# A change to a kernel

A Trainium2 kernel in raw Bass. Each change is traced through the code before it is run; then its result is given, and at the end why.

## The inputs

From the reference program:

~~~python
D_MODEL = 1024
BATCH = 1
SEQ = 512
DEPTH = 1
CHUNK = 64
MIX_WIDTH = D_MODEL
LRU_WIDTH = MIX_WIDTH // 2
ATT_WIDTH = MIX_WIDTH - LRU_WIDTH
LRU_BLOCKS = 8
LRU_BLOCK_W = LRU_WIDTH // LRU_BLOCKS
CONV_W = 4
LRU_C = 8.0
ATT_HEADS = 8
ATT_HEAD_DIM = ATT_WIDTH // ATT_HEADS
Q_BLOCK = 128
D_FF = -(-8 * D_MODEL // (3 * 256)) * 256
IN_COLS = 2 * LRU_WIDTH + 3 * ATT_WIDTH
EPS = 1e-6
GRID_W = 64
HEAD_DIM = 64
NA_HEADS = 8
NA_KH_MAX = 8
NA_KW = 16
NA_QBLK = 16
NA_BAND = 2 * NA_KW
NA_W = NA_HEADS * HEAD_DIM
GQA_HEADS = 8
GQA_KV_HEADS = 2
GQA_QBLK = 128
ROPE_THETA = 10000.0
GQA_Q_W = GQA_HEADS * HEAD_DIM
GQA_KV_W = GQA_KV_HEADS * HEAD_DIM
MEM_TOKENS = 256
MEM_HEADS = 4
MEM_HEAD_DIM = 128
MEM_W = MEM_HEADS * MEM_HEAD_DIM
N_BRANCH = 3
BRANCH_WIDTH = 512
GATE_W = N_BRANCH * D_MODEL
IN_W = 3 * NA_W + GQA_Q_W + 2 * GQA_KV_W + MEM_W + GATE_W
N_EXPERTS = 16
EC_CAPACITY_FACTOR = 2
D_FF_EXPERT = 1024
LN_EPS = 1e-5
RMS_EPS = 1e-6
NEG_INF = -1e30
def setup_inputs(seed=0):
    out = dict(first_inputs(seed))
    for name, value in second_inputs(seed + 1).items():
        if name != "x":
            out[name + "_2"] = value
    return out
def setup_inputs(seed=0):
    import zlib
    import numpy as np
    out = dict(_drawn_inputs(seed))
    spreads = {}
    factors = {'b_rg': 8.0,
     'b_ig': 8.0,
     'b_gate_2': 8.0,
     'na_rpb_2': 28.167,
     'gqa_q_gain_2': 8.0,
     'gqa_k_gain_2': 8.0,
     'ln2_b_2': 2.751}
    for name, (base, spread) in spreads.items():
        noise = np.random.default_rng([zlib.crc32(name.encode()), seed]).standard_normal(out[name].shape)
        drawn = base * np.exp(spread * noise) if base else spread * noise
        out[name] = __import__('jax').numpy.asarray(drawn.astype(out[name].dtype))
    for name, factor in factors.items():
        out[name] = (out[name] * factor).astype(out[name].dtype)
    return out
~~~

## The kernel

This version passes the check below. Parts that the changes do not touch are left out, as marked.

~~~python
from contextlib import ExitStack
import numpy as np
import concourse.bass as bass
from concourse import mybir
P = 128
S = 512
D = 1024
KT = D // P
TT = S // P
UC = 256
DFF = 2816
E = 16
CAP = 64
DFE = 1024
M = 256
QE = 4
# ... lines 17 to 21 left out
ALPHA = 2.0 ** 0.25
# ... lines 23 to 33 left out
V_GMIX, V_GFFN, V_CW, V_CB, V_BRG, V_BIG, V_LAM, V_GLRU, V_GATT, V_BG, V_GQ = 0, 8, 16, 32, 36, 40, 44, 48, 52, 56, 80
V_N = 80 + 128
V_GFIN = V_N
class Step:
    def __init__(self, kind, counts, after=None, kw=None, dst=None, src=None,
                 u=None, w=None, c0=0, K=KT, mode=None, evac=None, nt=S, row0=0, who=(), r0=0,
                 dh=None, dl=None, nf=0, T=TT, k0=0, cols=UC, scale=None, perm=False, f32=False, const=1.0, n0=0,
                 d=0, grow=None, rows=None,
                 att=None, h=0, half=0, n=0, hs=(), qt=(), nkt=(), a=None):
        self.kind, self.counts, self.after, self.kw, self.dst, self.src = kind, counts, after, kw, dst, src
        self.u, self.w, self.c0, self.K, self.mode, self.evac = u, w, c0, K, mode, evac
        self.nt, self.row0, self.who, self.r0 = nt, row0, who, r0
        self.dh, self.dl, self.nf, self.T, self.scale = dh, dl, nf, T, scale
        self.perm, self.f32, self.const, self.n0 = perm, f32, const, n0
        self.d, self.grow, self.rows = d, grow, rows
        self.k0, self.cols = k0, cols
        self.att, self.h, self.half, self.n, self.qt, self.nkt, self.a = att, h, half, n, qt, nkt, a
        self.hs = hs
        self.c = self.o = None
def number(plan):
    at = {}
    for st in plan:
        st.at = dict(at)
        for s, n in st.counts.items():
            at[s] = at.get(s, 0) + n
        st.end = dict(at)
    return at
def build(nc, x, w_in, w_out, w_ffn_in, w_ffn_out, mem, w_in2, w_memkv, w_branch, w_out2, w_router,
          w_gu, w_down, w_rg, w_ig, rows, rpb, vecs, consts, out):
    ctx = ExitStack()
    base = (nc.sbuf_base + 63) // 64 * 64
    def at(name, kb, shape, dt=F32):
        return nc.alloc_sbuf_tensor_at(name, shape, dt, offset=base + int(kb * 1024), align_bytes=32)
    def sem(name):
        return ctx.enter_context(nc.semaphore(name))
    XH = at("XH", 0, [P, KT, S], F32R)
    XL = at("XL", 16, [P, KT, S], F32R)
    YSQ = at("YSQ", 24, [P, 4, S])
    X2T = at("X2T", 0, [P, KT, S])
    WH = at("WH", 32, [P, 2, KT * UC], F32R)
    WL = at("WL", 48, [P, 2, KT * UC], F32R)
    AH = at("AH", 64, [P, KT, S], F32R)
    AL = at("AL", 80, [P, KT, S], F32R)
    XN = at("XN", 64, [P, TT, D])
# ... lines 78 to 95 left out
    GQT = at("GQT", 88, [P, TT, 512])
# ... lines 97 to 99 left out
    RAW = at("RAW", R0, [P, 2, KT * UC])
# ... lines 101 to 119 left out
    LNC = at("LNC", 180.9375, [P, 2, KT])
# ... lines 121 to 150 left out
    YHM = at("YHM", 40, [P, D], F32R)
# ... lines 152 to 172 left out
    ps = [ctx.enter_context(nc.psum_tensor(f"bank{i}", [P, 512], F32)) for i in range(8)]
    LIN, SB, TR, PV = ps[0:3], ps[3:5], ps[5:7], ps[7]
    TXB = [TR[0], TR[1], SB[0], SB[1]]
# ... lines 176 to 178 left out
    TX8 = [TR[0], TR[1], SB[0], SB[1], LIN[1], LIN[2], LIN[0], TR[0]]
# ... lines 180 to 183 left out
    names = """w_hi w_lo res evA evD act_hi act_lo tx_ps tx_hi tx_lo ms sd rc nrm conv gmm sig ysm w0_hi w0_lo
# ... lines 185 to 192 left out
    win_rpb = nc.dram_tensor("win_rpb", (16, 120, 48), F32, kind="Internal").ap()
    win_in = sem("win_in")
    rows2_in = sem("rows2_in")
    wr_in = sem("wr_in")
    lnc_in = sem("lnc_in")
    gfin_in = sem("gfin_in")
    late_in = sem("late_in")
    def wait(e, name, values, less=0):
        v = values.get(name, 0) - less
        if v > 0:
            e.wait_ge(s[name], v)
    plan = []
    units, results, txs = [], [], []
    narrow = []
    lin_of, prev_of = [], []
    def add(kind, counts, **kw):
        st = Step(kind, counts, **kw)
# ... lines 210 to 221 stand in the diff
            else:
                sh.append("act" if (r + len(units)) % 2 else "dve")
        counts = dict(w_hi=1, w_lo=1, res=nres, evA=sh.count("act"), evD=sh.count("dve"))
        if evac == "ffn":
            counts.update(act_hi=1, act_lo=1)
        if split:
            counts.update(res=split, evA=sh[:split].count("act"), evD=sh[:split].count("dve"))
        st = add("unit", counts, u=len(units), w=w, c0=c0, K=K, mode=mode, evac=evac, dst=dst, src=src,
                 nt=nt, row0=row0, who=sh, r0=len(results), k0=k0, cols=512 if mode == "wide" else UC, kw=kw)
        units.append(st)
        take_banks(st)
        st.now = range(split or nres)
        return st
    def rest(st, now=None):
        now = now or range(len(st.now), len(st.who))
        sh = [st.who[r] for r in now]
        more = add("rest", dict(res=len(sh), evA=sh.count("act"), evD=sh.count("dve")), a=st)
        more.now = now
        return more
    def in_two(*args, first=1, **kw):
        made = []
        return [lambda: made.append(unit(*args, split=first, **kw)), lambda: rest(made[0])]
    def in_parts(*args, parts, **kw):
        made = []
        def part(i):
            return lambda: rest(made[0], range(i, i + 1)) if i else made.append(unit(*args, split=1, **kw))
        return [part(i) for i in range(parts)]
    def take_banks(st):
        for r in range(len(st.who)):
            b = (len(results) if not lin_of else lin_of[-1] + 1) % (2 if narrow else 3)
            prev_of.append(max((i for i, c in enumerate(lin_of) if c == b), default=None))
            lin_of.append(b)
            results.append((st, r))
    def tx(src, dh, dl, nf, T, scale=None, perm=False, f32=False, const=1.0, **kw):
        st = add("tx", dict(tx_ps=nf, tx_hi=nf, tx_lo=0 if f32 else nf), src=src, dh=dh, dl=dl, nf=nf,
                 T=T, scale=scale, perm=perm, f32=f32, const=const, n0=len(txs), kw=kw)
        txs.extend([st] * nf)
        return st
# ... lines 260 to 266 stand in the diff
        return add("rms", dict(sd=TT, rc=TT, nrm=TT), src=src, dst=dst, d=d, grow=grow, kw=kw)
    atts = []
    def attention(kind, heads, halves, fill, after):
        n = heads * halves
        mine = []
        narrow.append(True)
        def s_step(i):
            h, half = divmod(i, halves)
            if kind == "stick":
                half = halves - 1 - half
            a = add("S", dict(qk=2), att=kind, h=h, half=half, n=len(atts), after=after(i), r0=len(results))
            a.counts.update(dict(e_ab=2) if kind == "stick" else dict(mx=2))
            if kind != "mem":
                a.hs, a.qt = [2 * h, 2 * h + 1], [half, half]
            else:
                a.hs, a.qt = [h, h], [2 * half, 2 * half + 1]
            a.nkt = [half + 1] * 2 if kind == "stick" else [4, 4] if kind == "gqa" else [2, 2]
            a.keyed = keyed[i // 8] if kind == "stick" else nak0 if kind == "na" and i < 8 else a.after
# ... lines 285 to 292 left out
        def fill_step(i):
            for f in fill.get(i, ()):
# ... lines 295 to 309 left out
    win, win2 = w_in[0], w_in2[0]
    def memk(j):
        return lambda: unit(w_memkv[0], UC * j, KT, "F", "copy", dst=lambda r: MKT[:, 2 * j + r, :], src="m", nt=M)
    def memv(j):
        return lambda: unit(w_memkv[0], 512 + UC * j, KT, "T", "copy", dst=lambda r: MV[:, :, UC * j:UC * j + UC],
                            src="m", nt=M)
    rms(X, XN, D, ready=x_in)
    tx(XN, XH, XL, KT, TT, scale=V_GMIX, feeds="x", by_token=True)
    for j in range(2):
        unit(win, UC * j, KT, "F", "copy", dst=lambda r, j=j: LX[:, 2 * j + r, 3:])
        if j == 0:
            lxu = plan[-1]
            tx(MEMT[:, :, 0:4 * P], MH[:, 0:4, :], ML[:, 0:4, :], 4, 2, landed=(mem_in, 16), feeds="m")
            add("conv", dict(conv=1), after=lxu, half=0)
            add("lprep", dict(lexp=1, lgl=1))
    add("conv", dict(conv=1), after=plan[-1], half=1)
    tx(MEMT[:, :, 4 * P:8 * P], MH[:, 4:8, :], ML[:, 4:8, :], 4, 2, landed=(mem_in, 16), feeds="m")
    def lg(j):
        return unit(win, 512 + UC * j, KT, "F", "copy", dst=lambda r: LG[:, 2 * j + r, :])
# ... lines 329 to 334 left out
    def made(args, kw, now):
        return unit(*args, **kw) if now else (args, kw)
    def queries(j, now=True):
        return made((win, 1024 + UC * j, KT, "F", "scaled"), dict(dst=lambda r: QT[:, 2 * j + r, :], scale=0.125), now)
    def keys(j, now=True):
        return made((win, 1536 + UC * j, KT, "F", "copy"), dict(dst=lambda r: KTT[:, 2 * j + r, :]), now)
    def vals(j, now=True):
        return made((win, 2048 + UC * j, KT, "T", "copy"),
                    dict(dst=lambda r: VT[:, 2 * r:2 * r + 2, UC * j:UC * j + UC]), now)
    qkv, keyed = [], []
    add("ahead", {}, u=len(units) + 1)
    add("lroot", dict(lsq=2, lin=1), after=lgu)
# ... lines 347 to 352 left out
    def norm_sum():
        st = add("lnorm", dict(res=1, evA=1, lrs=1), after=qkv[1], who=["act"], r0=len(results))
        take_banks(st)
    def out_half(j, h, unit=unit, **kw):
        return unit(w_out[0], 512 * j, 4, "wide", "accX", src=("xl", "ya")[h], row0=512 * h, part=h, **kw)
    def halves(part):
        return in_two(*part[0], **part[1])
    q1, k1, v1 = (halves(f(1, False)) for f in (queries, keys, vals))
    fill = {0: [q1[0]], 1: [q1[1]], 2: [k1[0]], 3: [lambda: keyed.append(k1[1]())], 4: [v1[0]],
            5: [lambda: qkv.append(v1[1]())],
            6: [lambda: add("lsquare", dict(ysq=1), after=qkv[1]), lambda: add("lsum", dict(ysm=1)), memk(0)],
            7: [lambda: add("lsplit", dict(yhi=4, ylo=4), after=qkv[1])], 8: [memk(1), norm_sum],
            **dict(zip((9, 10, 12, 13, 14, 15, 16, 17),
                       ([f] for j in range(2) for f in out_half(j, 0, in_parts, parts=TT))))}
    stick_last = attention("stick", 4, 4, fill, lambda i: qkv[i // 8])
    add("asum", dict(ass=1, asq=1, arc=1, rat=1), after=stick_last)
    add("gains", {})
    for j in range(2):
# ... lines 371 to 377 stand in the diff
        for k0 in (0, 4):
            for j in range(2):
                last = f0 + k0 + 4 >= 22 and j == 1
                made = unit(w_ffn_out[0], 512 * j, min(4, nf - k0), "wide", "accX", src="a", k0=k0,
                            row0=P * (f0 + k0), later=max(0, nf - k0 - 4), split=2 * last, lows_later=last)
                if last:
                    add("ahead", {}, u=len(units))
# ... lines 385 to 391 stand in the diff
        return (win2, 512 + UC * j, KT, "F", evac), dict(dst=lambda r: KTT[:, 2 * j + r, :], scale=1.0)
    def nav(j):
        return (win2, 1024 + UC * j, KT, "T", "copy"), dict(dst=lambda r: VN[:, 2 * r:2 * r + 2, UC * j:UC * j + UC])
    def gqm(j):
        return (win2, 2304 + UC * j, KT, "F", "scaled"), dict(dst=lambda r: QM[:, 2 * j + r, :], scale=float(P) ** -0.5)
    def gate_home(g, j):
        return MG[:, 2 * j:2 * j + 2, :] if g == 0 else GT[(2 * g + j // 2 - 2) % 3][:, j % 2, :, :]
    def gate(g, j):
        return (win2, 2816 + D * g + UC * j, KT, "F", "gate"), dict(g=g, j=j)
    def branch(g, j):
        return (w_branch[0, g], UC * j, 4, "F", "branch"), dict(src=f"y{g}", g=g, j=j)
    def whole(part):
        args, kw = part
        return unit(*args, **kw)
    def pieces_of(*parts):
        return [f for args, kw in parts for f in in_two(*args, **kw)]
    bands = []
# ... lines 409 to 415 stand in the diff
            bias = add("bias", {})
    kvu = [unit(win2, 2048, KT, "T", "copy", dst=lambda r: KVT[:, 2 * r:2 * r + 2, :], split=1)]
    def rope_tile(t):
        add("rope", dict(rope=1, rxn=1, rope_p=1), half=t, after=kvu[t // 2])
    rope_tile(0)
    kvu.append(rest(kvu[0]))
    naq0 = pieces_of(naq(0))
    naq0[0]()
    rope_tile(1)
    naq0[1]()
    add("ahead", {}, u=len(units) + 1)
    nak0 = pieces_of(nak(0, "scaled"))
    nak0[0]()
    rope_tile(2)
    nak0 = nak0[1]()
    add("ahead", {}, u=len(units) + 1)
    rope_tile(3)
    narrow.append(True)
# ... lines 434 to 445 left out
    tx(GQT, QG, None, 4, TT, f32=True, const=0.125, loose=True)
    gqm_parts[0]()
    gq = tx(KVT, KG, None, 2, TT, f32=True, twice=True, loose=True)
    gqm_parts[1]()
    small = pieces_of(gqm(1), branch(0, 0), gate(1, 2), branch(0, 1), gate(1, 3), branch(0, 2), gate(2, 0),
                      branch(0, 3), gate(2, 1))
    gl = attention("gqa", 4, 4, {i: [f] for i, f in enumerate(small)}, lambda i: gq)
    b0_last = units[-1]
    small = pieces_of(branch(1, 0), branch(1, 1), gate(2, 2), branch(1, 2), branch(1, 3), gate(2, 3))
# ... lines 455 to 458 left out
    for j in range(4):
        whole(branch(2, j))
# ... lines 461 to 470 left out
    for k0 in (0, 4):
        for j in range(2):
            unit(w_out2[0], 512 * j, 4, "wide", "accX" if k0 else "mixX", k0=k0, row0=P * k0,
                 later=KT - k0 - 4)
    last_mix = plan[-1]
    ln1 = add("ln", dict(ms=TT, sd=TT, rc=TT - 1, t1A=TT - 1, t1D=1), after=plan[-1])
# ... lines 477 to 480 left out
    for st, r in results:
# ... lines 482 to 486 left out
    for st in txs:
# ... lines 488 to 490 left out
    SRC = {"x": (XH, XL), "xl": (XH[:, 0:4], XL[:, 0:4]), "ya": (YAH, YAL), "m": (MH, ML), "a": (AH, AL), "y0": (YH2, YL2), "y1": (YH3, YL3),
           "y2": (YH2, YL2)}
    def bank_free(e, st, n):
        if prev_of[n] is not None:
            evacuated(e, prev_of[n])
        if lin_of[n] == 2:
# ... lines 497 to 512 left out
    def pieces(a, b):
        bank = TR[b][:, :].rearrange("p (k q) -> p k q", k=2)
        if a.nkt[0] >= 2 * b + 2:
            return [(PT[:, 2 * b:2 * b + 2, :], bank)]
        return [(PT[:, 2 * b, :], bank[:, 0, :])]
# ... lines 518 to 526 left out
    def evacuated(e, n):
        a, d = res_shares[n]
        if a:
            e.wait_ge(s["evA"], a)
        if d:
            e.wait_ge(s["evD"], d)
    def score_bank_free(e, a, j):
        for n in range(a.r0 - 1, -1, -1):
            if ps[lin_of[n]] is score_bank(a, j):
                evacuated(e, n)
                break
        q = score_prev[2 * a.n + j]
        if q is not None:
            b = atts[q // 2]
            name = {"stick": "e_ab", "na": "mx"}.get(b.att)
            if name:
                e.wait_ge(s[name], b.at.get(name, 0) + q % 2 + 1)
            else:
                e.wait_ge(s["p"], q + 1)
    def shaped(st, bank):
        if st.mode == "F":
            return bank[:, :st.nt]
        if st.mode == "wide":
            return bank[:, :]
        return bank[:, :].rearrange("p (t c) -> p t c", t=2)
    def features(a):
        if a.att == "stick":
            q = slice(a.qt[0] * P, a.qt[0] * P + P)
            return PV[:, 0:P], YAH[:, a.h, q], YAL[:, a.h, q]
        hi, lo = (YH3, YL3) if a.att == "gqa" else (YH2, YL2)
        if a.att == "mem":
            q = slice(2 * a.half * P, 2 * a.half * P + 2 * P)
            return PV[:, 0:2 * P], hi[:, a.h, q], lo[:, a.h, q]
        if a.att == "gqa":
            q = slice(a.half * P, a.half * P + P)
            return PV[:, 0:P], hi[:, a.h, q], lo[:, a.h, q]
        hi, lo = (v[:, a.h, :].rearrange("p (r b c) -> p b c r", r=8, b=4)[:, a.half] for v in (hi, lo))
        return PV[:, 0:P].rearrange("p (c r) -> p c r", c=16), hi, lo
# ... lines 565 to 568 left out
    def rotate(engine, link, t, two, i, factors, op):
# ... lines 570 to 574 left out
        q = GQT[:, t, :].rearrange("p (h c) -> p h c", h=8)
# ... lines 576 to 585 left out
    GU = [LIN[0], LIN[1], LIN[2], PV]
    YB = [[LIN[2], PV] if g % 2 else SB for g in range(E // 2 - 2)] + [[LIN[2], PV], LIN[0:2]]
# ... lines 588 to 596 left out
    def ring_place(n):
        return place_of.get(n)
# ... lines 599 to 601 left out
    LAST = E // 2 - 1
# ... lines 603 to 695 left out
    def experts_act(act, chain):
# ... lines 697 to 701 left out
        for k in range(0, KT, 2):
            act.wait_ge(s["xt_ps"], k + 1)
            A(X2T[:, k, :], TX8[k][:, :], ACT.Identity, scale=LNC[:, 0, k:k + 1],
              bias=LNC[:, 1, k:k + 1]).then_inc(s["xtA"], 1)
        act.wait_ge(s["lgp"], 1)
        A(LGP[:, :], PV[:, :], ACT.Copy).then_inc(s["lgc"], 1)
# ... lines 708 to 719 left out
        A(LTR[:, :], CST[:, C_LT:C_LT + P], ACT.Identity, scale=-1.0,
          bias=CST[:, C_ONE:C_ONE + 1]).then_inc(s["rtok"], 1)
        A(ONR[:, :], ones, ACT.Copy).then_inc(s["rtok"], 1)
        def outputs(g):
# ... lines 724 to 726 left out
            dst = Y7 if g == LAST else YHM
            for h in range(2):
                if g == LAST:
                    act.wait_ge(row_half, h + 1)
                A(dst[:, 512 * h:512 * h + 512], YB[g][h][:, :], ACT.Copy, scale=GCOL[:, g:g + 1]).then_inc(yh, 1)
        def residual_rows(q):
            act.wait_ge(row1_ps, q + 1)
            A(LN1R[:, q // 2, 512 * (q % 2):512 * (q % 2) + 512], LIN[q % 2][:, :], ACT.Copy,
              scale=ALPHA).then_inc(spread1, 1)
# ... lines 736 to 742 left out
        def scaled(n):
            act.wait_ge(fct, n + 1)
            rows = X[:, n, :] if n < TT else ROW6[:, :]
            A(rows, rows, ACT.Copy, scale=ST[:, S_REC[n]:S_REC[n] + 1]).then_inc(s["ftn"], 1)
        def tokens(p, batches):
            for d in (2 * j + i for j in batches for i in range(2)):
                act.wait_ge(gth, KT * p + d + 1)
                bank = SB[d % 2][:, 0:QE * CAP]
                A(XS[p % 2][:, d, :, :], bank.rearrange("p (e c) -> p e c", e=QE), ACT.Identity,
                  scale=LNC[:, 0, d:d + 1], bias=LNC[:, 1, d:d + 1]).then_inc(xsc, 1)
# ... lines 753 to 758 left out
        def hidden(g):
            for i in range(2):
                act.wait_ge(tp, 2 * g + i + 1)
                bank = (LIN if g == LAST else TR)[i]
                A(HT[:, g % 2, 4 * i:4 * i + 4, :], bank[:, :].rearrange("p (f s) -> p f s", s=P),
# ... lines 764 to 804 left out
    def experts_dve(dve, chain):
        V, link = nc.vector, chain.link
# ... lines 807 to 811 left out
        lg = LIN[0][:, 0:TT * E].rearrange("p (t e) -> p t e", e=E)
# ... lines 813 to 835 left out
        least = LIN[1][:, 0:E].unsqueeze(1).to_broadcast([P, TT, E])
# ... lines 837 to 839 left out
        link(V.tensor_tensor(CSUM[:, :, :, :], LIN[2][:, 0:2 * TT * E].rearrange("p (s t e) -> p s t e", s=2, e=E),
# ... lines 841 to 849 left out
        def slot_columns(p):
# ... lines 851 to 853 left out
            for e in range(2):
                half = slice(CAP * e, CAP * e + CAP)
                gx = GX[half, :, :].rearrange("p j c -> p (j c)")
                c = 1 + QE * p + e
                ins = V.tensor_tensor(GCOL[half, 2 * p:2 * p + 2], gx[:, c:c + 37:36], gx[:, c + E:c + E + 37:36],
# ... lines 859 to 903 left out
        def centred(n, dst, src, gain):
            return V.scalar_tensor_tensor(dst, src, ST[:, S_MEAN[n]:S_MEAN[n] + 1], gain, ALU.subtract, ALU.mult)
# ... lines 906 to 967 left out
    def experts_pe(pe):
        T = nc.tensor
# ... lines 970 to 979 left out
        for name in ("evA", "evD"):
# ... lines 981 to 992 left out
        for k in range(KT):
            features_made(k)
            g = slice(32 * (k % 4), 32 * (k % 4) + 32)
            ins = T.matmul(PV[g, :], WR[:, k, :], X2T[:, k, :], start=k < 4, stop=k >= 4)
        ins.then_inc(s["lgp"], 1)
        pe.wait_ge(s["lgc"], 1)
        for t in range(TT):
            ins = T.matmul(LIN[0][:, E * t:E * t + E], LGP[:, t * P:t * P + P], SEL[:, :], start=True, stop=True)
# ... lines 1001 to 1007 left out
        for _ in range(29):
            T.matmul(LIN[0][:, :], X2H[:, 0, 0:P], X2H[:, 0, 0:S], start=True, stop=True)
        pe.wait_ge(s["top"], 1)
        T.transpose(LIN[1][:, 0:E], THR[0:E, :].to_broadcast([E, P]), ident[0:E, 0:E]).then_inc(s["ixp"], 1)
        pe.wait_ge(s["rtok"], 6)
        pe.wait_ge(s["top"], 2)
        sums = LIN[2][:, 0:2 * TT * E].rearrange("p (s t e) -> p s t e", s=2, e=E)
        T.matmul(LIN[2][:, 0:2 * TT * E], LTR[:, :], CHO[:, :, :, :].rearrange("p s t e -> p (s t e)"),
# ... lines 1016 to 1023 left out
        for _ in range(5):
            T.matmul(LIN[0][:, :], X2H[:, 0, 0:P], X2H[:, 0, 0:S], start=True, stop=True)
# ... lines 1026 to 1085 left out
        def hidden(g, scattered):
# ... lines 1087 to 1089 left out
            banks = LIN if g == LAST else TR
# ... lines 1091 to 1095 left out
        def spread_row(bank, first, landed):
            for h in range(2):
                r = first + h
                ins = T.matmul(bank[:, 256 * h:256 * h + 256], ident[0:16, r:r + 1].to_broadcast([16, P]), ROWS[:, :],
# ... lines 1100 to 1154 left out
        for n, (kind, x, c) in enumerate(order):
# ... lines 1156 to 1169 left out
            if c % 2:
# ... lines 1171 to 1179 left out
                if (kind, x) == ("D", LAST - 3) and c in (1, 5):
                    for h in range(2):
# ... lines 1182 to 1186 left out
                        spread_row(LIN[h], 4 * (c // 4) + 2 * h, row1_ps)
# ... lines 1188 to 1220 left out
    def _(sp):
        for t in range(TT):
            sp.dma_start(X[:, t, :], xv[t]).then_inc(x_in[t], 16)
        for st in plan:
            if st.kind == "unit":
# ... lines 1226 to 1230 left out
                dst = RAW[:, u % 2, :K * st.cols].rearrange("p (k c) -> p k c", c=st.cols)
                if st.evac == "ffn":
                    for g in range(2):
                        src = st.w[:, g * DFF + st.c0:g * DFF + st.c0 + P].rearrange("(k p) c -> p k c", p=P)
                        sp.dma_start(dst[:, :, g * P:g * P + P], src).then_inc(raw_in[u % 2], 16)
                else:
                    src = st.w[st.row0:st.row0 + K * P, st.c0:st.c0 + st.cols].rearrange("(k p) c -> p k c", p=P)
                    for h in range(2):
                        kk = slice(h * K // 2, (h + 1) * K // 2)
                        sp.dma_start(dst[:, kk, :], src[:, kk, :]).then_inc(raw_in[u % 2], 16)
# ... lines 1241 to 1247 left out
    def _(pool):
# ... lines 1249 to 1262 left out
        with nc.allow_non_contiguous_dma(reason="a column per partition"):
            pool.dma_start(VEC[:, V_GFIN:V_GFIN + KT], rows[0].rearrange("(k p) -> p k", p=P)).then_inc(gfin_in, 16)
# ... lines 1265 to 1267 left out
        for st in plan:
# ... lines 1269 to 1277 left out
            elif st.kind == "band":
                wait(pool, "evA", st.at)
                wait(pool, "evD", st.at)
                cols = slice(256 * st.half, 256 * st.half + 256)
                bs = (0, 8, 24, 32)[st.h]
                for b in range(2):
                    for a in range(2):
                        pool.dma_start(VB[(2 * b + a) * 32:(2 * b + a) * 32 + 32, st.h, :, cols],
                                       VN[a * 64 + bs:a * 64 + bs + 32, b::2, cols]).then_inc(s[f"band{st.half}"], 16)
            elif st.kind == "rope":
                t = st.half
# ... lines 1289 to 1316 left out
    def _(act):
# ... lines 1318 to 1326 left out
        def split_hi(u):
# ... lines 1328 to 1332 left out
            if u >= 2:
                act.wait_ge(s["res"], units[u - 1].r0)
# ... lines 1335 to 1338 left out
        def evacuate(st, now):
            if st.evac == "gate" and st.kw["g"] == 1 and st.kw["j"] < 2:
                act.wait_ge(s["band1"], 16 * 4 * 4)
            if st.evac == "gate" and st.kw["g"] == 0:
                wait(act, "rope", now.at)
                wait(act, "rope_p", now.at)
                wait(act, "res", mem_last.end)
            for r in now.now:
                n, who = st.r0 + r, st.who[r]
                bank = LIN[lin_of[n]]
                if st.evac == "ffn" and r == 1:
                    act.wait_ge(s["evD"], res_shares[n][1])
# ... lines 1351 to 1355 left out
                if st.evac == "ffn":
                    ins = A(FG[:, st.kw["f"] % 2, :], bank[:, :], ACT.Silu)
                elif st.evac == "gate":
                    wait(act, "evD", now.at)
                    ins = A(gate_home(st.kw["g"], st.kw["j"])[:, r, :], bank[:, :], ACT.Tanh, scale=0.5,
                            bias=vec(V_BG + 8 * st.kw["g"] + 2 * st.kw["j"] + r))
                elif st.evac == "naq":
                    ins = A(st.dst(r).rearrange("p (b c r) -> p r b c", b=4, c=16),
                            bank[:, :].rearrange("p (r b c) -> p r b c", r=8, b=4), ACT.Copy, scale=0.125)
                elif st.evac == "scaled":
                    ins = A(st.dst(r), bank[:, :], ACT.Copy, scale=st.kw["scale"])
                else:
                    ins = A(st.dst(r), shaped(st, bank), ACT.Copy)
                ins.then_inc(s["evA"], 1)
        def pre_scores(a):
# ... lines 1371 to 1373 left out
            for j in range(2):
# ... lines 1375 to 1378 left out
                A(SK[:, n % 2, j, :nk], score_bank(a, j)[:, :nk], ACT.Sigmoid, scale=-1.0)
                A(SE[:, n % 2, j, :nk], score_bank(a, j)[:, :nk], ACT.Sigmoid).then_inc(s["e_ab"], 1)
        def exponentials(a):
# ... lines 1382 to 1385 left out
            for j in range(2):
                nk = a.nkt[j] * P
                act.wait_ge(s["mx"], a.at.get("mx", 0) + j + 1)
# ... lines 1389 to 1392 left out
        for st in plan:
            k = st.kind
            if k == "unit":
# ... lines 1396 to 1399 left out
            elif k == "tx":
                for f in range(st.nf):
                    act.wait_ge(s["tx_ps"], st.n0 + f + 1)
                    src, dst = tx_bank(st, f)[:, :st.T * P], st.dh[:, f, :]
                    if "by_token" in st.kw:
                        src = ps[f][:, :]
                    scale = st.const if st.scale is None else vec(st.scale + f)
                    A(dst, src, ACT.Copy, scale=scale).then_inc(s["tx_hi"], 1)
                    if "by_token" in st.kw and f == KT // 2 - 1:
                        half = slice(KT // 2 * UC, KT * UC)
                        A(WH[:, 0, half], RAW[:, 0, half], ACT.Copy).then_inc(s["w_hi"], 1)
            elif k == "rms" and "ready" in st.kw:
                for t in range(TT):
                    act.wait_ge(st.kw["ready"][t], 16)
                    link(A(XN[:, t, :], st.src[:, t, :], ACT.Square, accum_out=ST[:, t:t + 1]))
                    if t == 0:
                        act.wait_ge(consts_in, 32)
                    A(ST[:, 4 + t:5 + t], ST[:, t:t + 1], ACT.Sqrt, scale=1.0 / st.d, bias=eps6).then_inc(s["sd"], 1)
                split_hi(0)
                act.wait_ge(vec_in, 16)
            elif k == "rms":
# ... lines 1421 to 1423 left out
                for t in range(TT):
                    wait(act, "evD", st.at, TT - 1 - t)
                    dump = (XN[:, t, :] if t == TT - 1 else
                            (PB[:, t, :, :] if t < 2 else PT[:, :, :]).rearrange("p a b -> p (a b)"))
                    link(A(dump, st.src[:, t, :], ACT.Square, accum_out=ST[:, t:t + 1]))
                    A(ST[:, 4 + t:5 + t], ST[:, t:t + 1], ACT.Sqrt, scale=1.0 / st.d, bias=eps6).then_inc(s["sd"], 1)
            elif k == "ln":
                for t in range(TT):
                    act.wait_ge(s["ms"], st.at.get("ms", 0) + t + 1)
                    A(ST[:, 4 + t:5 + t], ST[:, 97 + 2 * t:98 + 2 * t], ACT.Sqrt,
                      bias=CST[:, C_EPS5:C_EPS5 + 1]).then_inc(s["sd"], 1)
                    if t < TT - 1:
                        act.wait_ge(s["rc"], st.at.get("rc", 0) + t + 1)
                        A(X[:, t, :], X[:, t, :], ACT.Identity, scale=ST[:, 8 + t:9 + t],
# ... lines 1438 to 1443 left out
            elif k == "lgate":
                for c in range(4):
                    for w, dst in enumerate((LR, LI)):
                        act.wait_ge(s["gmm"], 2 * c + w + 1)
                        A(dst[:, c, :], (SB, TR)[c % 2][w][:, :], ACT.Sigmoid,
                          bias=vec((V_BRG, V_BIG)[w] + c)).then_inc(s["sig"], 1)
            elif k == "lprep":
                link(A(ST[:, 32:36], vec(V_LAM, 4), ACT.Abs))
                link(A(ST[:, 32:36], ST[:, 32:36], ACT.Exp, scale=-1.0))
                link(A(ST[:, 36:40], vec(V_LAM, 4), ACT.Relu, scale=-1.0))
                A(ST[:, 32:36], ST[:, 32:36], ACT.Ln, bias=one).then_inc(s["lexp"], 1)
            elif k == "ldecay":
# ... lines 1456 to 1458 left out
                for c in range(4):
                    A(LTH[:, c, :], LR[:, c, :], ACT.Tanh, scale=ST[:, 40 + c:41 + c])
                for c in range(4):
                    ins = A(LR[:, c, :], LR[:, c, :], ACT.Exp, scale=ST[:, 44 + c:45 + c])
                ins.then_inc(s["lt"], 1)
            elif k == "lroot":
                wait(act, "evA", st.after.end)
                wait(act, "evD", st.after.end)
# ... lines 1467 to 1469 left out
            elif k == "lsquare":
                act.wait_ge(s["lrec"], 1)
                wait(act, "res", st.after.end)
                A(YSQ[:, :, :], YL_[:, :, :], ACT.Square).then_inc(s["ysq"], 1)
            elif k == "lnorm":
                act.wait_ge(s["res"], st.r0 + 1)
                A(ST[:, 32:36], LIN[lin_of[st.r0]][:, 0:TT], ACT.Sqrt, scale=1.0 / 512, bias=eps6).then_inc(s["evA"], 1)
                act.preload_act_table_set("sigmoid_and_others")
            elif k == "lsplit":
                wait(act, "res", st.after.end)
                for c in range(4):
                    A(XH[:, c, :], YL_[:, c, :], ACT.Copy, scale=vec(V_GLRU + c)).then_inc(s["yhi"], 1)
            elif k == "rope":
                act.wait_ge(s["rms_q"], st.half + 1)
# ... lines 1484 to 1497 left out
            elif k == "asum":
                act.wait_ge(s["asq"], 1)
                A(ST[:, 36:40], ST[:, 124:128], ACT.Sqrt, scale=1.0 / 512, bias=eps6).then_inc(s["arc"], 1)
            elif k == "O" and st.a.att == "stick":
# ... lines 1502 to 1504 left out
                A(hi, src, ACT.Copy, scale=vec(V_GATT + st.a.h)).then_inc(s["ohi"], 1)
# ... lines 1506 to 1511 left out
            elif k == "msplit":
                wait(act, "evD", st.at)
                wait(act, "res", st.at)
                for f in range(st.n0, st.n0 + st.n):
                    A(XH[:, f, :], MG[:, f, :], ACT.Copy, scale=0.5).then_inc(s["ms_hi"], 1)
        experts_act(act, chain)
    @block.vector
    def _(dve):
        chain = Chain(dve, "dve_chain")
        link = chain.link
        V = nc.vector
# ... lines 1523 to 1536 left out
        def evacuate(st, now):
            for r in now.now:
                if st.who[r] != "dve":
                    continue
                n = st.r0 + r
                bank = LIN[lin_of[n]]
                dve.wait_ge(s["res"], n + 1)
                if st.evac in ("accX", "mixX"):
                    xs = X[:, r, st.c0:st.c0 + st.cols]
                if st.evac == "ffn":
                    f = st.kw["f"]
                    dve.wait_ge(s["evA"], res_shares[n][0])
                    V.tensor_tensor(FP[:, f % 2, :], bank[:, :], FG[:, f % 2, :], ALU.mult).then_inc(s["evD"], 1)
                    dve.wait_ge(s["evD"], res_shares[n][1])
                    dve.wait_ge(s["act_hi"], st.end["act_hi"])
                    V.tensor_tensor(AL[:, f, :], FP[:, f % 2, :], AH[:, f, :].bitcast(F32),
                                    ALU.subtract).then_inc(s["act_lo"], 1)
                elif st.evac == "accX":
                    dve.wait_ge(s["evD"], st.at["evD"])
                    if "part" in st.kw:
                        dve.wait_ge(s["rat" if st.kw["part"] else "lrs"], 1)
                        c = 32 + 4 * st.kw["part"] + r
                        V.scalar_tensor_tensor(xs, shaped(st, bank), ST[:, c:c + 1], xs, ALU.mult,
                                               ALU.add).then_inc(s["evD"], 1)
                        continue
                    V.tensor_tensor(xs, shaped(st, bank), xs, ALU.add).then_inc(s["evD"], 1)
                    if st.u >= last_mix.u - 1:
                        dve.wait_ge(s["evD"], res_shares[n][1])
                        c = 48 + 12 * r + 6 * (st is last_mix)
                        link(V.bn_stats(ST[:, c:c + 6], xs))
                    if st is last_mix:
                        V.bn_aggr(ST[:, 96 + 2 * r:98 + 2 * r], ST[:, 48 + 12 * r:60 + 12 * r].rearrange(
# ... lines 1569 to 1574 stand in the diff
                elif st.evac == "branch":
                    dve.wait_ge(s["evA"], now.at["evA"])
                    m, g = MG[:, 2 * st.kw["j"] + r, :], gate_home(st.kw["g"], st.kw["j"])[:, r, :]
                    if st.kw["g"] == 0:
                        V.scalar_tensor_tensor(m, g, 1.0, bank[:, :], ALU.add, ALU.mult).then_inc(s["evD"], 1)
                    else:
                        link(V.scalar_tensor_tensor(g, g, 1.0, bank[:, :], ALU.add, ALU.mult))
                        V.tensor_tensor(m, m, g, ALU.add).then_inc(s["evD"], 1)
                else:
                    V.tensor_copy(st.dst(r), shaped(st, bank)).then_inc(s["evD"], 1)
        def deviation(t):
            dve.wait_ge(s["sd"], ln1.at.get("sd", 0) + t + 1)
            link(V.reciprocal(ST[:, 8 + t:9 + t], ST[:, 4 + t:5 + t]))
            V.tensor_scalar(ST[:, 12 + t:13 + t], ST[:, 96 + 2 * t:97 + 2 * t], ST[:, 8 + t:9 + t], -1.0,
                            ALU.mult, ALU.mult).then_inc(s["rc"], 1)
        def weights(a):
            n, v = a.n, [0, 0]
# ... lines 1592 to 1651 left out
        def rope(st):
            H = 10
            xn, t12, _ = rope_views()
            wait(dve, "evA", st.after.end)
            wait(dve, "evD", st.after.end)
            t = st.half
            if t:
                dve.wait_ge(s["rope_p"], t)
            q = GQT[:, t, :].rearrange("p (h c) -> p h c", h=8)
# ... lines 1661 to 1677 left out
        for st in plan:
            k = st.kind
            if k == "unit":
                if not st.kw.get("lows_later"):
# ... lines 1682 to 1687 left out
            elif k == "tx" and not st.f32:
                for f in range(st.nf):
# ... lines 1690 to 1693 left out
                    if st.scale is None:
                        ins = V.tensor_tensor(lo, src, hi, ALU.subtract)
                    else:
                        ins = V.scalar_tensor_tensor(lo, src, vec(st.scale + f), hi, ALU.mult, ALU.subtract)
                    ins.then_inc(s["tx_lo"], 1)
                    if "by_token" in st.kw and f == KT // 2 - 1:
                        half = slice(KT // 2 * UC, KT * UC)
                        dve.wait_ge(s["w_hi"], 1)
                        V.tensor_tensor(WL[:, 0, half], RAW[:, 0, half], WH[:, 0, half].bitcast(F32),
                                        ALU.subtract).then_inc(s["w_lo"], 1)
            elif k == "rms" and "ready" in st.kw:
                for t in range(TT):
# ... lines 1706 to 1708 left out
                    V.tensor_scalar(XN[:, t, :], X[:, t, :], ST[:, 8 + t:9 + t], None, ALU.mult).then_inc(s["nrm"], 1)
# ... lines 1710 to 1712 left out
            elif k == "rms":
                if st is fin:
                    dve.wait_ge(gfin_in, 16)
                for t in range(TT):
# ... lines 1717 to 1720 left out
                    V.tensor_scalar(st.dst[:, t, :], st.src[:, t, :], r, None, ALU.mult).then_inc(s["nrm"], 1)
            elif k == "grow":
                dve.wait_ge(rows_in, 16)
                for t in range(TT):
                    V.tensor_tensor(X[:, t, :], XN[:, t, :], GFIN[:, :], ALU.mult).then_inc(s["grown"], 1)
            elif k == "ln":
                wait(dve, "evD", st.at)
# ... lines 1728 to 1736 left out
            elif k == "conv":
                wait(dve, "evA", st.after.end)
                wait(dve, "evD", st.after.end)
                if st.half == 0:
# ... lines 1741 to 1743 left out
                last = 2 * st.half + 1
# ... lines 1745 to 1782 left out
            elif k == "asum":
                dve.wait_ge(s["ass"], 1)
                V.tensor_reduce(ST[:, 124:128], PV[:, 256:272].rearrange("p (h t) -> p t h", h=4), AX,
# ... lines 1786 to 1788 left out
            elif k == "lsplit":
                for c in range(4):
                    dve.wait_ge(s["yhi"], c + 1)
                    V.scalar_tensor_tensor(XL[:, c, :], YL_[:, c, :], vec(V_GLRU + c), XH[:, c, :].bitcast(F32),
# ... lines 1793 to 1808 left out
            elif k == "msplit":
                for f in range(st.n0, st.n0 + st.n):
                    wait(dve, "ms_hi", st.at, st.n0 - f - 1)
                    V.scalar_tensor_tensor(XL[:, f, :], MG[:, f, :], 0.5, XH[:, f, :].bitcast(F32),
# ... lines 1813 to 1815 left out
    def _(pe):
        T = nc.tensor
        pe.wait_ge(consts_in, 32)
        def product(st, now):
# ... lines 1820 to 1831 left out
            if st.evac == "branch":
                wait(pe, "o", y_done[st.kw["g"]].end)
            i0 = plan.index(st)
            fresh = plan[i0 - 1] if i0 else None
            if fresh is not None and fresh.kind == "tx" and fresh.kw.get("feeds") == st.src:
                step_by = (s["tx_lo"], fresh.at.get("tx_lo", 0) + 1, fresh.kw.get("k0", 0))
            else:
                step_by = None
            if step_by is None:
                fed = [q for q in plan[:i0] if q.kind == "tx" and (q.dh is XHs or q.kw.get("feeds") == st.src)]
                if fed:
                    wait(pe, "tx_lo", fed[-1].end)
            else:
                wait(pe, "tx_lo", fresh.at)
            if st.u >= mix_first:
                wait(pe, "ms_lo", st.at, st.kw["later"])
            waited = set()
            def tile_there(k):
                if step_by and k not in waited and k >= step_by[2]:
                    waited.add(k)
                    pe.wait_ge(step_by[0], step_by[1] + k - step_by[2])
            for r in now.now:
# ... lines 1854 to 1859 stand in the diff
                        if st.u == 0 and k == KT // 2:
                            pe.wait_ge(s["w_lo"], 1)
                        tile_there(k)
                        hi, lo = XHs[:, k, :st.nt], XLs[:, k, :st.nt]
                        T.matmul(bank[:, :st.nt], wh[:, k, c], hi, start=k == 0, stop=False)
                        T.matmul(bank[:, :st.nt], wh[:, k, c], lo, start=False, stop=False)
                        ins = T.matmul(bank[:, :st.nt], wl[:, k, c], hi, start=False, stop=k == st.K - 1)
                elif st.mode == "wide":
                    t = slice(r * P, r * P + P)
                    for k in range(st.K):
                        tile_there(st.k0 + k)
                        hi, lo = XHs[:, st.k0 + k, t], XLs[:, st.k0 + k, t]
                        T.matmul(bank[:, :], hi, wh[:, k, :], start=k == 0, stop=False)
                        T.matmul(bank[:, :], hi, wl[:, k, :], start=False, stop=False)
                        ins = T.matmul(bank[:, :], lo, wh[:, k, :], start=False, stop=k == st.K - 1)
                else:
                    for i in range(2):
                        t = slice((2 * r + i) * P, (2 * r + i + 1) * P)
                        o = bank[:, i * UC:i * UC + UC]
                        for k in range(st.K):
                            tile_there(k)
# ... lines 1881 to 1907 left out
        def square_sum(a):
            c = 256 + 4 * a.h + a.qt[0]
            pe.wait_ge(s["sq"], a.n + 1)
            return T.matmul(PV[:, c:c + 1], SQ[:, :], ones[:, 0:1], start=True, stop=True)
# ... lines 1912 to 1920 left out
        for st in plan:
            k = st.kind
            if k == "unit":
# ... lines 1924 to 1926 left out
            elif k == "tx":
# ... lines 1928 to 1930 left out
                    pe.wait_ge(s["nrm"], t + 1)
                    for f in range(st.nf):
                        ins = T.transpose(ps[f][:, t * P:t * P + P], st.src[:, t, f * P:f * P + P], ident)
                        if t == TT - 1:
                            ins.then_inc(s["tx_ps"], 1)
                if "by_token" in st.kw:
                    continue
                for name in () if "loose" in st.kw else ("nrm", "o"):
                    wait(pe, name, st.at)
                wait(pe, "rope", st.at)
                wait(pe, "rope_p", st.at)
                banks_idle(st)
                wait(pe, "p", st.at)
                wait(pe, "e_ab", st.at)
                for f in range(st.nf):
                    bank = tx_bank(st, f)
                    if tx_before(st, f) >= st.n0:
                        hi, lo = tx_free[tx_before(st, f)]
# ... lines 1949 to 1954 stand in the diff
                            for half in (bank[0:64, q], bank[64:P, q]):
                                ins = T.matmul(half, st.src[:, t, f * 64:f * 64 + 64], ident, start=True, stop=True)
                            continue
                        ins = T.transpose(bank[:, q], st.src[:, t, f * P:f * P + P], ident)
                    ins.then_inc(s["tx_ps"], 1)
            elif k == "lgate":
                pe.wait_ge(bd_in, 64)
                pe.wait_ge(s["conv"], 2)
                banks_idle(st)
                for c in range(4):
                    for w in range(2):
                        if c >= 2:
                            pe.wait_ge(s["sig"], 2 * (c - 2) + w + 1)
                        T.matmul((SB, TR)[c % 2][w][:, :], BD[:, w, c, :], LC[:, c, :],
                                 start=True, stop=True).then_inc(s["gmm"], 1)
            elif k == "lnorm":
                pe.wait_ge(s["ysm"], 1)
                bank_free(pe, st, st.r0)
                for t in range(TT):
                    ins = T.matmul(LIN[lin_of[st.r0]][:, t:t + 1], YSQ[:, 0, t * P:t * P + P], ones[:, 0:1],
# ... lines 1975 to 1979 left out
            elif k == "S":
                wait(pe, "evA", st.keyed.end)
                wait(pe, "evD", st.keyed.end)
# ... lines 1983 to 1997 left out
            elif k == "O":
                a = st.a
                for name in ("band0", "band1", "evA", "evD"):
                    wait(pe, name, a.after.end)
# ... lines 2002 to 2004 left out
                for kt in range(a.nkt[0]):
                    first, last = kt == 0, kt == a.nkt[0] - 1
                    if a.att == "mem":
                        ins = T.matmul(PV[:, 0:2 * P], values(a, 0, kt), PT[:, kt, 0:2 * P], start=first, stop=last)
                        continue
                    for j in range(2):
                        ins = T.matmul(PV[64 * j:64 * j + 64, 0:P], values(a, j, kt), PT[:, kt, j * P:j * P + P],
# ... lines 2012 to 2062 left out
~~~

## The check

Each version is built for the chip and then run in the instruction-level simulator with its race detector on. The run must end, and the outputs must be finite and agree with the reference within bounds. A version can fail by a data race, a semaphore race, a deadlock, NaN or inf, wrong values, a read of memory that it has not written, or a refusal by the build. The simulator fills memory that was never written with NaN and refuses most reads of bytes that still belong to an earlier tile.

## Change 1, to the kernel above

~~~diff
--- before.py
+++ after.py
@@ -210,12 +210,12 @@
         plan.append(st)
         return st
     def unit(w, c0, K, mode, evac, dst=None, src="x", nt=S, row0=0, k0=0, split=0, **kw):
-        nres = {"F": 2, "T": nt // 256, "wide": TT}[mode]
+        nres = {"F": 2, "T": nt // 256, "wide": nt // P}[mode]
         sh = []
         for r in range(nres):
             if evac == "ffn":
                 sh.append("act" if r == 0 else "dve")
-            elif evac in ("accX", "mixX", "branch"):
+            elif evac in ("accX", "mixX", "branch", "onto"):
                 sh.append("dve")
             elif evac in ("gate", "naq", "scaled"):
                 sh.append("act")
@@ -260,7 +260,7 @@
     def tx_bank(st, f):
         if "six" not in st.kw:
             return TXB[(st.n0 + f) % 4]
-        return (*TXB, PV, LIN[(st.kw["six"] + 2) % 3])[f % 6]
+        return (*TXB, PV, LIN[st.kw["six"]])[f % 6]
     def tx_before(st, f):
         return st.n0 + f - (6 if "six" in st.kw else 4)
     def rms(src, dst, d, grow=None, **kw):
@@ -371,7 +371,7 @@
         out_half(j, 1)
     rms(X, XN, D, after=plan[-1])
     memv(0)()
-    tx(XN, XH, XL, KT, TT, scale=V_GFFN, feeds="x", six=lin_of[-1])
+    tx(XN, XH, XL, KT, TT, scale=V_GFFN, feeds="x", six=(lin_of[-1] + 2) % 3)
     for f0, nf in ((0, 8), (8, 8), (16, 6)):
         for f in range(f0, f0 + nf):
             unit(w_ffn_in[0], P * f, KT, "F", "ffn", f=f - f0)
@@ -385,7 +385,7 @@
                     rest(made)
     fin = rms(X, XN, D, after=plan[-1], out=True)
     mem_last = memv(1)()
-    tx(XN, XH, XL, KT, TT, scale=V_GFIN, feeds="x", six=lin_of[-1])
+    tx(XN, XH, XL, KT, TT, scale=V_GFIN, feeds="x", six=lin_of[-1], after=mem_last)
     def naq(j):
         return (win2, UC * j, KT, "F", "naq"), dict(dst=lambda r: QT[:, 2 * j + r, :])
     def nak(j, evac="copy"):
@@ -409,7 +409,8 @@
     def na_band():
         bands.append(add("band", {f"band{len(bands) // 4}": 16 * 4}, half=len(bands) // 4, h=len(bands) % 4))
     for j in range(2):
-        unit(win2, 1536 + UC * j, KT, "T", "copy", dst=lambda r, j=j: GQT[:, 2 * r:2 * r + 2, UC * j:UC * j + UC])
+        half = unit(win2, 1536, 4, "wide", "onto" if j else "copy", dst=lambda r: GQT[:, r, :], k0=4 * j, row0=512 * j,
+                    base=half if j else None)
         if j == 0:
             add("grow", dict(grown=TT))
             save = add("save", dict(saved=16))
@@ -1569,6 +1570,9 @@
                             "p (i c) -> p i c", i=2)).then_inc(s["ms"], 1)
                         if r < TT - 1:
                             deviation(r)
+                elif st.evac == "onto":
+                    evacuated(dve, st.kw["base"].r0 + r)
+                    V.tensor_tensor(st.dst(r), shaped(st, bank), st.dst(r), ALU.add).then_inc(s["evD"], 1)
                 elif st.evac == "mixX":
                     dve.wait_ge(xre_in, 16)
                     V.scalar_tensor_tensor(xs, xs, ALPHA, shaped(st, bank), ALU.mult, ALU.add).then_inc(s["evD"], 1)
@@ -1854,6 +1858,8 @@
                 n = st.r0 + r
                 bank = LIN[lin_of[n]]
                 bank_free(pe, now, n)
+                if step_by and fresh.kw.get("six") == lin_of[n]:
+                    tile_there(5)
                 if st.mode == "F":
                     c = slice(P * r, P * r + P)
                     for k in range(st.K):
@@ -1949,6 +1955,8 @@
                         pe.wait_ge(s["tx_hi"], hi)
                         if lo:
                             pe.wait_ge(s["tx_lo"], lo)
+                    if f == 5 and "after" in st.kw:
+                        evacuated(pe, st.kw["after"].r0)
                     for t in range(st.T):
                         q = slice(t * P, t * P + P)
                         if "twice" in st.kw:
~~~

### Trace

**Step 1. The hunks in order.**
- `unit`: `nres` for "wide" becomes `nt // P`, and evac "onto" is assigned to "dve".
- `tx_bank`: the sixth bank is now `LIN[st.kw["six"]]` directly.
- FFN tx: `six=(lin_of[-1] + 2) % 3`.
- Final-norm tx: `six=lin_of[-1], after=mem_last`.
- GQA queries: two T units (256 columns, K=8) become two wide units (512 columns, K=4, `k0=4*j`, `row0=512*j`). The second adds onto GQT.
- DVE evacuation: new "onto" branch, waiting through `evacuated`, then reading PSUM and GQT.
- PE product: `tile_there(5)` before a result whose bank equals the tx's `six`.
- PE tx: at `f == 5` with "after", `evacuated(pe, mem_last.r0)`.

**Step 2. Result counts.** The default `nt=S=512` and P=128 give 4, equal to TT. No printed wide call passes `nt`, so older wide units keep 4 results. `counts` derives evA and evD from `sh`. The base unit alternates engines, so it has two act and two dve results. The onto unit has evD=4 and res=4. The branch increments evD once per result, and four results match four. The query results grow from 4 to 8, while the number of units stays 2, so the `u % 2` weight and RAW slots are unchanged.

**Step 3. Weights.** `cols` is 512 for "wide", so K*cols = 4*512 = 2048 = KT*UC, exactly one RAW/WH/WL slot. The load takes rows 512j to 512j+511 and columns 1536 to 2047. NA uses 3*512 = 1536 columns and the GQA queries the next 512, so the range is right. Two loads of 16 per unit still reach `raw_in`. The views `wh` and `wl` are built in unprinted lines; `out_half` uses the same wide, K=4 form.

**Step 4. FFN tx bank.** The old value was `LIN[(lin_of[-1] + 2) % 3]`; the caller now computes the same number. Only where it is computed has moved. The next unit is F mode: r=0 has bank last+1 and goes through all eight `tile_there(k)`. At r=1 the bank equals `six`, and 5 is already in `waited`. The added call emits nothing.

**Step 5. Final tx, f=5.** Let b be the bank of mem_last. `memv(1)` has T mode and nt=256, hence one result, so `mem_last.r0` is precisely the result in b. Could the transpose overwrite b before it is copied out? At f=5, `evacuated(pe, st.kw["after"].r0)` waits on that result's evA/evD shares before `T.transpose`. Could this block for ever? Both ACT and DVE meet the mem_last step before the tx step in the plan, and its product is earlier on PE, so the copy needs nothing from the transpose. f=6 and f=7 go to TXB[0] and TXB[1], guarded by `tx_free[tx_before]`, six back.

**Step 6. Base unit on PE.** The plan entry before it is the tx with feeds "x", so `step_by` = (tx_lo, at+1, 0).
- r=0: bank b+1. `bank_free` waits for the former result there; k=0..3 wait for tx_lo at+1 to at+4.
- r=1: bank b+2. Its k tiles are already waited.
- r=2: bank b equals `six`. Has the f=5 transpose left the bank? `tile_there(5)` waits for tx_lo = at+6. In `elif k == "tx" and not st.f32`, DVE produces that sixth low from the transposed source and from `hi`, so ACT's read has ended too. Both readers are done.
- r=3: bank b+1 again; `bank_free` waits for r=0's evacuation.

Leaving the old bank b+2 in place would have exposed r=1, since only tiles 0..3 are waited for; moving to b puts the reuse at r=2, where the added wait stands. PV held f=4, whose next users come after later x units that wait for all tx_lo.

**Step 7. Onto unit on PE.** Its predecessor is the bias step, after grow and save. The printed `add("grow", ...)` already separates it from the tx, so `step_by` is None. `wait(pe, "tx_lo", fed[-1].end)` then covers all eight lows, and each low follows its high. Reads are `XHs[:, 4 + k, t]`, k=0..3, tiles 4 to 7, beside weight rows 512 to 1023. Groups start at k=0 and stop at k=3 over the full 512-column bank. No two groups are open in one bank. The three products per k keep the hi/lo expansion, and base plus onto is the full K=1024 sum.

**Step 8. GQT writes and the sum.** Base: `A(st.dst(r), shaped(st, bank), ...)` or `tensor_copy`, [128,512] from bank to `GQT[:, r, :]`. Onto r=0: does DVE read GQT tile 0 after its writer, even when that writer is ACT? `evacuated(dve, st.kw["base"].r0 + r)` waits for that result's share on either engine. For a tile DVE itself wrote, evD is waited as well. The Trainium skill, in "VectorE: DVE Perf Modes", warns that queue order alone does not make a same-engine read after write safe; this wait supplies it. `res_shares` is filled in unprinted lines, but `bank_free` relies on the same meaning. The onto result waits for `res >= n + 1` at the top of the loop, so its bank is complete.

**Step 9. Legality.** The add has one PSUM input and one SBUF input, all fp32, and writes SBUF. "PSUM — Partial Sum Buffer" allows at most one PSUM tensor input to a VectorE instruction; here there is exactly one. In-place output matches the input element for element.

**Step 10. GQT memory.** It spans KiB 88 to 96, over `AL[:, 4:8]`. The FFN's last users of AL are matmuls earlier on PE; "TensorE: Matmul & The Clock Gate" says matmuls complete in program order, so `res` of the base unit covers those reads. XN ends at 80, so grow and the transposes do not touch GQT. Tensors placed in the omitted lines cannot be judged.

**Step 11. Readers of GQT.** Rope tile t on DVE waits evA and evD of `st.after.end`, with kvu later in the plan than both query units. Those totals include the extra evD. The query tx waits for rope and rope_p. No reader can see a half sum.

**Step 12. Rotation shift.** Four additional results advance the rotation by one bank. `prev_of`, `bank_free`, `score_bank_free` and `split_hi`'s `units[u - 1].r0` are computed from the lists, so they follow. The additional wait under `if lin_of[n] == 2` and `banks_idle` are partly unprinted; no printed line has a fixed bank number for these results.

**Step 13. Names.** `base=half if j else None` reads `half` only at j=1, after assignment. The lambda has no j, and both units want the same destination. `after` in tx lands in `st.kw`, where the test looks for it.

**Step 14. Weighing.** The riskiest new access is the base unit's r=2 matmul into the bank that f=5 just used. It is closed by `tile_there(5)`, with `evacuated(pe, ...)` closing the earlier side. The add onto GQT is closed by its own `evacuated`. No cycle or lost count appeared. The remaining risk lies in omitted lines on bank 2. The forecast is a pass.

Verdict before the run: it passes the check (chance of passing: 85 in 100).

### Result

The version passed the check. It also gave the right result on a Trainium2 chip.

## Why change 1 passed

A near version failed with a data race:

~~~text
PsumBankConflict: PSUM bank conflict (core 0): PE WRITE(bank2) and the earlier Activation READ(bank2) both use PSUM bank 2, partitions 0-31, and nothing orders them: the earlier instruction is Activation instruction #311 and engine PE is only synchronized with Activation instructions through #309.
Prior Instruction I-1820 : ACT Activation wait:S[tx_ps]>=30 out=[dt.float32r@XH_49_set+2560:[[4096, 128], [1, 512]]] in=[dt.float32@bank2_set:[[512, 128], [1, 512]], 0, dt.float32@VEC_125_set+213:[[216, 128], [1, 1]], 0] func=ActivationFunctionType.Copy  update:S[tx_hi]++1
[cut]
~~~

From that version to this one:

~~~diff
--- before.py
+++ after.py
@@ -261,5 +261,5 @@
         if "six" not in st.kw:
             return TXB[(st.n0 + f) % 4]
-        return (*TXB, PV, LIN[(st.kw["six"] + 2) % 3])[f % 6]
+        return (*TXB, PV, LIN[st.kw["six"]])[f % 6]
     def tx_before(st, f):
         return st.n0 + f - (6 if "six" in st.kw else 4)
@@ -372,5 +372,5 @@
     rms(X, XN, D, after=plan[-1])
     memv(0)()
-    tx(XN, XH, XL, KT, TT, scale=V_GFFN, feeds="x", six=lin_of[-1])
+    tx(XN, XH, XL, KT, TT, scale=V_GFFN, feeds="x", six=(lin_of[-1] + 2) % 3)
     for f0, nf in ((0, 8), (8, 8), (16, 6)):
         for f in range(f0, f0 + nf):
@@ -386,5 +386,5 @@
     fin = rms(X, XN, D, after=plan[-1], out=True)
     mem_last = memv(1)()
-    tx(XN, XH, XL, KT, TT, scale=V_GFIN, feeds="x", six=lin_of[-1])
+    tx(XN, XH, XL, KT, TT, scale=V_GFIN, feeds="x", six=lin_of[-1], after=mem_last)
     def naq(j):
         return (win2, UC * j, KT, "F", "naq"), dict(dst=lambda r: QT[:, 2 * j + r, :])
@@ -1859,4 +1859,6 @@
                 bank = LIN[lin_of[n]]
                 bank_free(pe, now, n)
+                if step_by and fresh.kw.get("six") == lin_of[n]:
+                    tile_there(5)
                 if st.mode == "F":
                     c = slice(P * r, P * r + P)
@@ -1954,4 +1956,6 @@
                         if lo:
                             pe.wait_ge(s["tx_lo"], lo)
+                    if f == 5 and "after" in st.kw:
+                        evacuated(pe, st.kw["after"].r0)
                     for t in range(st.T):
                         q = slice(t * P, t * P + P)
~~~

The easiest place to break is the first "wide" query unit, which follows the final tx directly. With K=4 it waits only for `tx_lo` of tiles 0 to 3, while f=5 of the tx occupies a LIN bank. Let b be mem_last's bank. The near version put f=5 in `LIN[(st.kw["six"] + 2) % 3]`, bank b+2, which is the bank of the unit's r=1.

The message fits: the ACT read writes `XH_49_set+2560` = 5*512 and scales by `VEC_125_set+213` = 208+5, so it is f=5. It is Activation #311, and PE is synchronized only through #309, two back, which matches f=3. The PE writer has no id in the message; it is likely r=1's first matmul.

In this version f=5 uses `LIN[st.kw["six"]]`, bank b, first reused by r=2. There `if step_by and fresh.kw.get("six") == lin_of[n]: tile_there(5)` waits for the sixth low. DVE forms that low from the source and `hi`, so ACT's read has ended too. On the earlier side, `evacuated(pe, st.kw["after"].r0)` holds the f=5 transpose until mem_last's result has left b.

The deciding rule, that two engines' accesses to one bank and quadrant must be ordered, comes from the message and from the PSUM page of the Trainium skill. Moving the bank without `tile_there(5)` was not run.

The trace in hindsight. The forecast was right. Step 6 decided it: it placed f=5 in the bank of r=2, found the wait for the sixth low, and said that the old bank b+2 would have exposed r=1 because only tiles 0 to 3 are waited for. The near version's message confirms that. Step 5 closed the other side with mem_last's single result.

Recounted: query results go from 4 to 8, the slot is 4*512 = 2048 columns, and GQT covers KiB 88 to 96.

Steps 3, 8, 10 and 12 leaned on left-out lines: the `wh`/`wl` views, `res_shares`, neighbouring tensors, and the extra wait for bank 2. The pass settles these doubts for the simulator, and the separate chip run gave the right result.

To carry over. When a product is cut to fewer K tiles, check whether the tile waits that remain still cover every PSUM bank that the preceding transposes used. A bank may have been protected only by waits for tiles that the shorter product no longer reads.
